# A change to a kernel

A Trainium2 kernel in Tile. Each change is traced through the code before it is run; then its result is given, and at the end why.

## The inputs

From the reference program:

~~~python
D_MODEL = 1024
BATCH = 1
SEQ = 256
DEPTH = 2
CONV_CH = D_MODEL // 2
CONV_WIDTH = 31
DIFF_QK_DIM = 64
DIFF_V_DIM = 2 * DIFF_QK_DIM
DIFF_HEADS = D_MODEL // 256
MOBA_HEAD_DIM = 64
MOBA_HEADS = D_MODEL // 128
MOBA_BLOCK = 256
MOBA_TOPK = 3
MOBA_Q_CHUNK = 32
ATTN_Q_BLOCK = 128
D_FF = 4 * D_MODEL
ROPE_THETA = 10000.0
N_BRANCHES = 3
LN_EPS = 1e-5
NEG = -1e30
DEEPNORM_ALPHA = (2.0 * DEPTH) ** 0.25
DEEPNORM_BETA = (8.0 * DEPTH) ** -0.25
COLS_CONV = 2 * CONV_CH
COLS_DIFF_QK = 2 * DIFF_HEADS * DIFF_QK_DIM
COLS_DIFF_V = DIFF_HEADS * DIFF_V_DIM
COLS_MOBA = MOBA_HEADS * MOBA_HEAD_DIM
COLS_GATE = N_BRANCHES * D_MODEL
IN_COLS = COLS_CONV + 2 * COLS_DIFF_QK + COLS_DIFF_V + 3 * COLS_MOBA + COLS_GATE
DEPTH_2 = 1
N_HEADS = 8
HEAD_DIM = 64
ATTN_WIDTH = N_HEADS * HEAD_DIM
KV_RANK = 128
IDX_HEADS = 8
IDX_DIM = 64
TOPK_MAX = 256
Q_BLOCK = 128
CHUNK = 128
GMLP_GROUPS = 4
GMLP_GROUP_DIM = 128
GMLP_WIDTH = GMLP_GROUPS * GMLP_GROUP_DIM
NUM_BUCKETS = 32
def setup_inputs(seed=0):
    out = dict(first_inputs(seed))
    for name, value in second_inputs(seed + 1).items():
        if name != "x":
            out[name + "_2"] = value
    return out
def setup_inputs(seed=0):
    import zlib
    import numpy as np
    out = dict(_drawn_inputs(seed))
    spreads = {}
    factors = {'b_gate': 5.037,
     'conv_b': 4.14,
     'conv_ln_g': 10.295,
     'conv_ln_b': 4.185,
     'lam_q1': 5.681,
     'lam_k1': 2.8,
     'lam_q2': 3.899,
     'lam_k2': 5.542,
     'diff_subln_g': 4.717,
     'b_ff1': 3.237,
     'kv_norm_g_2': 64.0,
     'ln_v_g_2': 162.52,
     'ln_v_b_2': 63.808,
     'b_spatial_2': 143.972,
     'norm1_g_2': 3.248,
     'norm2_g_2': 16.386,
     'router_group_b_2': 20.917,
     'router_expert_b_2': 50.815,
     'final_norm_g_2': 200.0,
     'rel_bias_2': 5.256}
    for name, (base, spread) in spreads.items():
        noise = np.random.default_rng([zlib.crc32(name.encode()), seed]).standard_normal(out[name].shape)
        drawn = base * np.exp(spread * noise) if base else spread * noise
        out[name] = __import__('jax').numpy.asarray(drawn.astype(out[name].dtype))
    for name, factor in factors.items():
        out[name] = (out[name] * factor).astype(out[name].dtype)
    return out
~~~

## The kernel

This version passes the check below. Parts that the changes do not touch are left out, as marked.

~~~python
import math
from contextlib import ExitStack
import numpy as np
import concourse.bass as bass
import concourse.tile as tile
from concourse import mybir
from concourse._compat import with_exitstack
F32 = mybir.dt.float32
F32R = mybir.dt.float32r
BF16 = mybir.dt.bfloat16
I32 = mybir.dt.int32
AF = mybir.ActivationFunctionType
OP = mybir.AluOpType
AX = mybir.AxisListType.X
PSUM = bass.MemoryType.PSUM
T = 256
D = 1024
DEPTH = 2
NEG = -1e30
ALPHA = (2.0 * DEPTH) ** 0.25
CAP = 64
NE = 32
def _tm(w):
    k, n = w.shape
    kk = 2048 // n
    return [w[i * kk * 128:(i + 1) * kk * 128].reshape(kk, 128, n).transpose(1, 0, 2).reshape(128, 2048)
            for i in range(k // (128 * kk))]
def _fm(w):
    k, n = w.shape
    nk = k // 128
    nt = 2048 // (nk * 128)
    out = []
    for i in range(n // (128 * nt)):
        b = w[:, i * nt * 128:(i + 1) * nt * 128].reshape(nk, 128, nt, 128)
        out.append(b.transpose(1, 2, 0, 3).reshape(128, 2048))
    return out
def _rope_perm():
    cols = []
    for bank in range(2):
        for half in range(2):
            for m in range(4):
                base = (bank * 4 + m) * 64 + half * 32
                cols.extend(range(base, base + 32))
    return np.array(cols)
_O1 = dict(ca=0, cg=512, dq=1024, dk=1536, dv=2048, mq=2560, mk=3072, mv=3584, g=4096)
_O2 = dict(q=0, ckv=512, qi=640, ki=1152, wi=1216, u=1224, v=1736, ga=2248, gb=3272)
def _stream(p):
    rp = _rope_perm()
    units = []
    def put(pieces):
        for i in range(0, len(pieces), 2):
            units.append(np.concatenate(pieces[i:i + 2], axis=1))
    for l in range(DEPTH):
        w = p["w_in"][l]
# ... lines 55 to 68 left out
        for i in range(9):
            if i < 8:
                put((_fm if i else _tm)(f1[:, i * 512:(i + 1) * 512]))
            if i:
                put(_tm(f2[(i - 1) * 512:i * 512]))
# ... lines 74 to 87 left out
    for u in units:
        _UNITS.append((off, u.shape[1] // 1024))
        off += u.size
    return np.concatenate([u.reshape(-1) for u in units])
_UNITS = []
def _experts(p):
    g, u, d = (p[k][0] for k in ("w_gate_2", "w_up_2", "w_down_2"))
    gu = np.concatenate([g.reshape(NE, 8, 128, 256), u.reshape(NE, 8, 128, 256)], axis=3)
    gu = gu.transpose(0, 2, 1, 3).reshape(NE, 128, 4096)
    dn = d.reshape(NE // 2, 2, 2, 128, 1024).transpose(0, 3, 1, 2, 4).reshape(NE // 2, 128, 4096)
    return gu, dn
_COLS = {}
def _colpack(p, second):
    parts, off = [], 0
    def put(name, a):
        nonlocal off
        full = np.zeros((128, a.shape[1]), np.float32)
        full[:a.shape[0]] = a
        parts.append(full)
        _COLS[name] = off
        off += a.shape[1]
    fm = lambda v: v.reshape(-1, 128).T
    for l in range(0 if second else DEPTH):
        put(f"bg{l}", fm(p["b_gate"][l]))
        put(f"cw{l}", p["conv_w"][l][:, 0].reshape(31, 4, 128).transpose(2, 1, 0).reshape(128, 124))
# ... lines 113 to 116 left out
        put(f"bf1{l}", fm(p["b_ff1"][l]))
    if not second:
        put("rel", p["rel_bias_2"])
        return np.concatenate(parts, axis=1)
    put("wuk", p["w_uk_2"][0].reshape(128, 512))
    put("wuv", p["w_uv_2"][0].reshape(128, 512))
    put("wsp", p["w_spatial_2"][0].transpose(2, 0, 1).reshape(128, 512))
    rw = np.concatenate([p["router_group_w_2"][0], p["router_expert_w_2"][0]], axis=1)
    put("rw", rw.reshape(8, 128, 36).transpose(1, 0, 2).reshape(128, 288))
# ... lines 126 to 128 left out
_SECOND = ("kvg", "rb", "rw", "wuk", "wuv", "wsp")
_ROWS = {}
def _rowpack(p):
    parts, off = [], 0
    def put(name, a):
        nonlocal off
        parts.append(a.reshape(-1))
        _ROWS[name] = (off, a.size)
        off += a.size
# ... lines 138 to 151 left out
def _t5_bucket(n):
    nf = np.maximum(n, 1).astype(np.float32)
    large = 16 + (np.log(nf / np.float32(16)) / np.float32(np.log(8.0)) * np.float32(16)).astype(np.int32)
    return np.where(n < 16, n, np.minimum(large, 31))
_CONS = {}
def _constpack():
    parts, off = [], 0
    def put(name, a):
        nonlocal off
        full = np.zeros((128, a.shape[1]), np.float32)
        full[:a.shape[0]] = a
        parts.append(full)
        _CONS[name] = off
        off += a.shape[1]
    put("id", np.eye(128, dtype=np.float32))
    i = np.arange(128)
    put("mneg", np.where(i[None, :] > i[:, None], np.float32(NEG), np.float32(0)))
    put("tri", (i[:, None] < i[None, :]).astype(np.float32))
    put("tril", (i[:, None] <= i[None, :]).astype(np.float32))
    pos = np.arange(T, dtype=np.float32)
    inv = (np.float32(10000.0) ** (-np.arange(0, 64, 2, dtype=np.float32) / np.float32(64))).astype(np.float32)
    ang = (pos[:, None] * inv[None, :]).astype(np.float32)
    cos, sin = np.cos(ang).T, np.sin(ang).T
    put("cos", np.tile(cos, (4, 1)).astype(np.float32))
    put("sin", np.tile(sin, (4, 1)).astype(np.float32))
    put("iota", np.tile(np.arange(64, dtype=np.float32)[None], (128, 1)))
    put("desc", np.tile((64 - np.arange(32, dtype=np.float32))[None], (128, 1)))
    m = np.arange(384)
    buck = _t5_bucket(np.maximum(255 - m, 0))
    put("buck", (np.arange(32)[:, None] == buck[None, :]).astype(np.float32))
    return np.concatenate(parts, axis=1)
def _pack(inputs):
    p = {k: np.asarray(v) for k, v in inputs.items()}
    x = p["x"][0]
    gu, dn = _experts(p)
    return {
        "ws": _stream(p),
        "wgu": gu,
        "wdn": dn,
        "cols": _colpack(p, False),
        "cols2": _colpack(p, True),
        "rows": _rowpack(p),
        "cons": _constpack(),
        "xt": x.reshape(2, 128, D).transpose(1, 0, 2).reshape(128, 2048),
        "xf": x.T.reshape(8, 128, T).transpose(1, 0, 2).reshape(128, 2048),
    }
@with_exitstack
def net_kernel(ctx: ExitStack, tc: tile.TileContext, ws, wgu, wdn, cols, cols2, rows, cons, xt, xf, out, dbg=None):
    nc = tc.nc
    V, S, G, PE, SP = nc.vector, nc.scalar, nc.gpsimd, nc.tensor, nc.sync
    dbg = dbg or (lambda name, ap: None)
    cp = ctx.enter_context(tc.tile_pool(name="cp", bufs=1))
    wrp = ctx.enter_context(tc.tile_pool(name="wrp", bufs=3))
    sp = ctx.enter_context(tc.tile_pool(name="sp", bufs=2))
    early = ExitStack()
    wsp = early.enter_context(tc.tile_pool(name="wsp", bufs=5))
    bp = early.enter_context(tc.tile_pool(name="bp", bufs=1))
    pools = {"u": early.enter_context(tc.tile_pool(name="up", bufs=17))}
    pp = ctx.enter_context(tc.tile_pool(name="pp", bufs=2, space=PSUM))
    def U(name, dt=F32):
        return pools["u"].tile([128, 1024], dt, tag="u", name=name)
    def B(name, tag, dt=F32):
        return pp.tile([128, 512], dt, tag="tm" if tag == "tm" else "w", name=name, bufs=4)
    def sm(name, n, dt=F32, bufs=None):
        size, nb = next(c for c in ((96, 16), (384, 8), (512, 6)) if n <= c[0])
        t = sp.tile([128, size], dt, tag=f"s{size}", name=name, bufs=nb)
        return t[:, :n]
    CW, NW = cons.shape[1], cols.shape[1]
    ct = cp.tile([128, CW], F32, name="ct")
    pt = bp.tile([128, NW], F32, name="pt")
    X0 = [U("x0"), U("x0")]
    wt = cp.tile([128, 1], F32, name="wt")
    G.memset(wt, 0.0)
    S.activation(wt, wt, AF.Tanh)
    def con(name, n):
        return ct[:, _CONS[name]:_CONS[name] + n]
    par2 = []
    def col(name, i=0, n=1):
        o = _COLS[name] + i
        if name in _SECOND:
            t = par2[o // 1024]
            return t[:, o % 1024:o % 1024 + n]
        return pt[:, o:o + n]
    ident = con("id", 128)
    identb = cp.tile([128, 128], BF16, name="identb")
    mneg3 = bp.tile([128, 384], BF16, name="mneg3")
    expo = cp.tile([128, 16], F32, name="expo")
    epsd = cp.tile([128, 2], F32, name="epsd")
    def row(name, tile_ap=None):
        o, n = _ROWS[name]
        t = U("row") if tile_ap is None else tile_ap
        SP.dma_start(t[:, :n], bass.AP(tensor=rows.tensor, offset=rows.offset + o, ap=[[0, 128], [1, n]]))
        return t[:, :n]
    def rstd(var, eps, n, scale=None):
        a = sm("rs_a", 16)
        if scale is None:
            V.tensor_scalar(a[:, :n], var, eps, None, op0=OP.add)
        else:
            V.tensor_scalar(a[:, :n], var, scale, eps, op0=OP.mult, op1=OP.add)
        r = sm("rs_r", 16, bufs=4)
        G.tensor_tensor(r[:, :n], a[:, :n], expo[:, :n], op=OP.pow)
        return r[:, :n]
    def rstd_rows(ss, eps):
        r = sm("rs_r", 16)
        G.tensor_tensor(r[:, 1:2], ss, epsd[:, 0:1] if eps == 1e-5 else epsd[:, 1:2], op=OP.add)
        G.tensor_tensor(r[:, 0:1], r[:, 1:2], expo[:, 0:1], op=OP.pow)
        return r[:, 0:1]
    def row32(name):
        r = row(name)
        S.activation(r, r, AF.Copy, scale=32.0)
        return r
    sources = [(bass.AP(tensor=ws.tensor, offset=ws.offset + o, ap=[[n * 1024, 128], [1, n * 1024]]), n)
               for o, n in _UNITS]
    ND = len(sources)
    for p in range(NE // 2):
        sources += [(wgu[2 * p], 4), (wgu[2 * p + 1], 4), (wdn[p], 4)]
    qmap = [(u, r) for u in range(ND) for r in range(sources[u][1])]
    raws, quarts, last_low = {}, {}, []
    LA = 2
    NX = 5
    def load(u):
        if u < len(sources) and u not in raws:
            n = sources[u][1]
            pool = pools["x"] if u >= ND and (u - ND) % (3 + NX) > 2 else wrp
            t = pool.tile([128, 4096], F32, tag="raw", name="raw")
            if u > 1:
                SP.dma_start(t[:, :n * 1024], sources[u][0])
            else:
                for r in range(n):
                    if u == 0 and r % 2 == 0:
                        SP.dma_start(X0[r // 2], xf[:, r * 512:(r + 2) * 512])
                    SP.dma_start(t[:, r * 1024:(r + 1) * 1024], sources[u][0][:, r * 1024:(r + 1) * 1024])
            if u == 1:
                SP.dma_start(ct, cons)
                SP.dma_start(pt, cols)
            raws[u] = t
    def ahead(u):
        for i in range(u + 1):
            if i < ND + 3 or "x" in pools:
                load(i)
    def split(q):
        if q in quarts or q >= len(qmap):
            return
        u, r = qmap[q]
        ahead(u)
        raw = raws[u][:, r * 1024:(r + 1) * 1024]
        wh = wsp.tile([128, 1024], F32R, tag="wh", name="wh")
        wl = wsp.tile([128, 1024], F32R, tag="wl", name="wl")
        S.activation(wh, raw, AF.Copy)
        i = V.tensor_tensor(wl, raw, wh.bitcast(F32), op=OP.subtract)
        if q == 3:
            last_low.append(i)
        quarts[q] = (wh, wl)
    state = {"q": 0}
    def quarter():
        q = state["q"]
        state["q"] += 1
        ahead(qmap[q][0] + 2)
        for i in range(LA + 1):
            split(q + i)
        return quarts.pop(q)
    def expert_raw(i):
        ahead(ND + i + 2 + NX)
        return raws[ND + i]
    def split2(h, l, src, scale=None):
        if scale is None:
            S.activation(h, src, AF.Copy)
            V.tensor_tensor(l, src, h.bitcast(F32), op=OP.subtract)
        else:
            S.activation(h, src, AF.Copy, scale=scale)
            V.scalar_tensor_tensor(l, src, scale, h.bitcast(F32), op0=OP.mult, op1=OP.subtract)
    class FM:
        def __init__(self, n, name):
            self.H = [U(name + "h", F32R) for _ in range(n)]
            self.L = [U(name + "l", F32R) for _ in range(n)]
        def h(self, k):
            return self.H[k // 4][:, (k % 4) * 256:(k % 4 + 1) * 256]
        def l(self, k):
            return self.L[k // 4][:, (k % 4) * 256:(k % 4 + 1) * 256]
    def mm3(o, lh, ll, rh, rl, first, last):
        PE.matmul(o, lh, rh, start=first, stop=False)
        PE.matmul(o, lh, rl, start=False, stop=False)
        PE.matmul(o, ll, rh, start=False, stop=last)
    def dense_fm(x, nt, nk, done, side=None):
        per = 1024 // (nk * 128)
        bank = None
        for q in range(nt // per):
            wh, wl = quarter()
            for j in range(per):
                n = q * per + j
                if n % 2 == 0:
                    bank = B("fm", "fm")
                o = bank[:, (n % 2) * 256:(n % 2 + 1) * 256]
                for k in range(nk):
                    c = (j * nk + k) * 128
                    mm3(o, wh[:, c:c + 128], wl[:, c:c + 128], x.h(k), x.l(k), k == 0, k == nk - 1)
                if n % 2 == 1 or n == nt - 1:
                    done(bank, n // 2)
            if side:
                side()
    def tm_tile(x, banks, t, k, wh, wl, first, last):
        s = slice(t * 128, (t + 1) * 128)
        for j, b in enumerate(banks):
            c = slice(j * 512, (j + 1) * 512)
            PE.matmul(b, x.h(k)[:, s], wh[:, c], start=first, stop=False)
            PE.matmul(b, x.h(k)[:, s], wl[:, c], start=False, stop=False)
            PE.matmul(b, x.l(k)[:, s], wh[:, c], start=False, stop=last)
    def dense_v(x, done, side=None, tags="tm", late=None):
        banks = [B("tm", tags), B("tm", tags)]
        qs = [quarter() for _ in range(4)]
        def go(t, ks, which, first, last):
            s = slice(t * 128, (t + 1) * 128)
            for i, k in enumerate(ks):
                c = slice((k % 2) * 512, (k % 2 + 1) * 512)
                for j, (xl, wl) in enumerate(which):
                    PE.matmul(banks[t], (x.l(k) if xl else x.h(k))[:, s], qs[k // 2][wl][:, c],
                              start=first and i + j == 0,
                              stop=last and i == len(ks) - 1 and j == len(which) - 1)
        lo, hi = range(4), range(4, 8)
        if late is None:
            for k in range(8):
                for t in range(2):
                    go(t, [k], [(0, 0), (0, 1), (1, 0)], k == 0, k == 7)
                if side and k in (3, 5):
                    side()
            done(banks[0], 0)
# ... lines 378 to 393 left out
    def dense_rows(x, banks, k0, nk, first, done=None):
        hold = 4 if done else 0
        qs = []
        for k in range(nk):
            w = quarter()
            if k < nk - hold:
                for t in range(2):
                    tm_tile(x, banks[t], t, k0 + k, w[0], w[1], first and k == 0, False)
            else:
                qs.append((k, w))
                tm_tile(x, banks[0], 0, k0 + k, w[0], w[1], first and k == 0, k == nk - 1)
        if done:
            done(0)
            for k, w in qs:
                tm_tile(x, banks[1], 1, k0 + k, w[0], w[1], first and k == 0, k == nk - 1)
            return done(1)
    def norm_rows(z, eps, sums, g, b):
# ... lines 411 to 413 left out
        if sums is None:
            S.activation(dump, z, AF.Square, accum_out=ss)
            r = rstd_rows(ss, eps)
            V.scalar_tensor_tensor(y, z, r, g, op0=OP.mult, op1=OP.mult)
        else:
            nm = sm("nnm", 1)
            V.tensor_scalar(nm, sums[:, 0:1], sums[:, 1:2], -1.0 / D, op0=OP.add, op1=OP.mult)
# ... lines 421 to 425 left out
    def to_fm(xn, t, x, full=None):
        for h in range(2):
            ps = B("tr", "at")
            for kk in range(4):
                k = 4 * h + kk
                src = xn[:, k * 128:(k + 1) * 128] if full is None else xn[h][:, kk * 128:(kk + 1) * 128]
                PE.transpose(ps[:, kk * 128:(kk + 1) * 128], src, ident)
            p3 = ps.rearrange("p (k t) -> p k t", k=4)
            at = lambda a: a.rearrange("p (k t) -> p k t", k=4)[:, :, t * 128:(t + 1) * 128]
            if full is not None:
                if h:
                    V.tensor_copy(at(full[h]), p3)
                else:
                    S.activation(at(full[h]), p3, AF.Copy)
            else:
                split2(at(x.H[h]), at(x.L[h]), p3)
    def scores(qr, kr, m):
        ps = B("sc", "tm")
        pb, c = (m % 2) * 64, (m // 2) * 256
        q = qr[pb:pb + 64, c:c + 256]
        k = kr[pb:pb + 64, c:c + 256]
        PE.matmul(ps[:, 0:128], q[:, 0:128], k[:, 0:128], start=True, stop=False)
        PE.matmul(ps[:, 0:128], identb, mneg3[:, 0:128], start=False, stop=True)
        PE.matmul(ps[:, 128:384], q[:, 128:256], k, start=True, stop=False)
        PE.matmul(ps[:, 128:384], identb, mneg3[:, 128:384], start=False, stop=True)
        return ps
    def softmax(src, sums):
        nm = sm("nm", 2, bufs=4)
        V.tensor_reduce(nm[:, 0:1], src[:, 0:128], AX, OP.max, negate=True)
        V.tensor_reduce(nm[:, 1:2], src[:, 128:384], AX, OP.max, negate=True)
        p = sm("pexp", 384, bufs=4)
        S.activation(p[:, 0:128], src[:, 0:128], AF.Exp, bias=nm[:, 0:1], accum_out=sums[:, 0:1])
        S.activation(p[:, 128:384], src[:, 128:384], AF.Exp, bias=nm[:, 1:2], accum_out=sums[:, 1:2])
        return p
    def probs_t(a):
        ps = B("pt", "at")
        PE.transpose(ps[:, 0:128], a[:, 0:128], ident)
        PE.transpose(ps[:, 128:256], a[:, 128:256], ident)
        PE.transpose(ps[:, 256:384], a[:, 256:384], ident)
        at = sm("aT", 384)
        S.activation(at, ps[:, 0:384], AF.Copy)
        return at
    def pv_fm(o, pb, at, v0, v1):
        PE.matmul(o[pb:pb + 64, 0:128], v0, at[:, 0:128], start=True, stop=True)
        PE.matmul(o[pb:pb + 64, 128:256], v0, at[:, 128:256], start=True, stop=False)
        PE.matmul(o[pb:pb + 64, 128:256], v1, at[:, 256:384], start=False, stop=True)
    def rope_done(dst, cosn, sinn):
        rr = {}
        def f(bank, i):
# ... lines 475 to 486 left out
            if i == 1:
                r4 = rr["t"].rearrange("p (b a t) -> p b a t", b=2, a=2)
                d4 = dst.rearrange("p (b j t) -> p b j t", b=2, j=2)
                for m in range(4):
                    for half in range(2):
                        po = (m % 2) * 64 + half * 32
                        SP.dma_start(d4[po:po + 32, :, m // 2, :], r4[32 * m:32 * m + 32, :, half, :])
        return f
    side_jobs = []
    attn_jobs = []
    def step(jobs):
        if jobs:
            try:
                next(jobs[0])
            except StopIteration:
                jobs.pop(0)
    def pump_attn(n=1):
        for _ in range(n):
            step(attn_jobs)
    def pump(n=1):
        for _ in range(n):
            step(side_jobs)
            step(attn_jobs)
            step(attn_jobs)
    RATES = dict(dq=(0, 2), dk=(3, 0), mv=(2, 4), mq=(0, 4), mk=(2, 2), g1=(2, 4), yb=(2, 4), g2=(2, 4),
                 yc=(0, 4), g0=(2, 4))
    due = [0, 0]
    def pace(name):
        def f():
            for i, jobs in enumerate((side_jobs, attn_jobs)):
                due[i] += RATES[name][i]
                while due[i] >= 2:
                    due[i] -= 2
                    step(jobs)
        return f
    def two(*jobs):
        jobs = list(jobs)
        while jobs:
            for j in list(jobs):
                try:
                    next(j)
                except StopIteration:
                    jobs.remove(j)
                yield
    def drain():
        while side_jobs:
            step(side_jobs)
        while attn_jobs:
            step(attn_jobs)
    cosq = bp.tile([128, 256], F32, name="cosq")
    sinq = bp.tile([128, 256], F32, name="sinq")
    bgh = bp.tile([128, 48], F32, name="bgh")
    clh = bp.tile([128, 16], F32, name="clh")
    lam = bp.tile([128, 2], F32, name="lam")
    sgc = bp.tile([128, 2], F32, name="sgc")
    hpad = bp.tile([128, 4, 286], F32, name="hpad")
# ... lines 543 to 581 left out
    R = [None, None]
    X = FM(2, "x")
    ahead(1)
    for h in range(2):
        V.tensor_copy(X.H[h], X0[h])
# ... lines 587 to 590 left out
    for l in range(DEPTH):
# ... lines 592 to 594 left out
        def take_v(dst):
            def f(bank, t):
                S.activation(dst[:, t * 512:(t + 1) * 512], bank, AF.Copy)
            return f
# ... lines 599 to 661 left out
        def take_a(bank, i):
            S.activation(asb[:, i * 512:(i + 1) * 512], bank, AF.Copy, scale=0.5)
        def take_g(bank, i):
            th = sm("cth", 512)
            S.activation(th, bank, AF.Tanh, scale=0.5)
            V.scalar_tensor_tensor(hpad[:, 2 * i:2 * i + 2, 30:286], th.rearrange("p (a t) -> p a t", a=2), 1.0,
                                   asb[:, i * 512:(i + 1) * 512].rearrange("p (a t) -> p a t", a=2),
                                   op0=OP.add, op1=OP.mult)
        dense_fm(x, 4, 8, take_a)
        dense_fm(x, 4, 8, take_g)
        def conv_job(l=l, ya=ya):
# ... lines 673 to 682 left out
            for t in range(2):
                ps = B("ct", "at")
                for c in range(4):
                    PE.transpose(ps[:, c * 128:(c + 1) * 128],
                                 acc[:, c * 256 + t * 128:c * 256 + (t + 1) * 128], ident)
                st = sm("cst", 6)
                V.bn_stats(st, ps)
                mv = sm("cmv", 2)
                V.bn_aggr(mv, st)
                r = rstd(mv[:, 1:2], 1e-5, 1)
                V.tensor_scalar(cn[:, t * 512:(t + 1) * 512], ps, mv[:, 0:1], r, op0=OP.subtract, op1=OP.mult)
                yield
            for hp in range(2):
# ... lines 696 to 712 left out
                yield
        side_jobs.append(conv_job())
        dense_fm(x, 4, 8, rope_done(dq, cosq, sinq), pace("dq"))
        dense_fm(x, 4, 8, rope_done(dk, cosk, sink), pace("dk"))
        attn_jobs.append(two(diff_job(0), diff_job(1)))
        dense_v(x, take_v(vm), pace("mv"))
        mq, mk = U("mq"), U("mk")
# ... lines 720 to 722 left out
        def moba_job(part, mq=mq, mk=mk, vm=vm, yc=yc, obm=obm):
            for h in range(part, 8, 2):
# ... lines 725 to 743 left out
                yield
        attn_jobs.append(two(moba_job(0), moba_job(1)))
        m = [U("m"), U("m")]
        M = None
        for bi, (br, y) in enumerate(((1, yb), (2, yc), (0, ya))):
            gt = [U("gt"), U("gt")]
            def take_gate(bank, i, gt=gt, br=br):
                for a in range(2):
                    n = 2 * i + a
                    S.activation(gt[n // 4][:, (n % 4) * 256:(n % 4 + 1) * 256], bank[:, a * 256:(a + 1) * 256],
                                 AF.Tanh, scale=0.5, bias=bgh[:, l * 24 + br * 8 + n:l * 24 + br * 8 + n + 1])
            dense_fm(x, 8, 8, take_gate, pace(("g1", "g2", "g0")[bi]))
            if bi < 2:
                while len(attn_jobs) > 1 - bi:
                    pump_attn()
            else:
                drain()
                M = FM(2, "M")
            def take_y(bank, i, gt=gt, bi=bi):
                g = gt[i // 2][:, (i % 2) * 512:(i % 2 + 1) * 512]
                d = m[i // 2][:, (i % 2) * 512:(i % 2 + 1) * 512]
                if bi == 0:
                    V.scalar_tensor_tensor(d, g, 1.0, bank, op0=OP.add, op1=OP.mult)
                else:
                    V.scalar_tensor_tensor(g, g, 1.0, bank, op0=OP.add, op1=OP.mult)
                    V.tensor_tensor(d, d, g, op=OP.add)
                if bi == 2:
                    s = slice((i % 2) * 512, (i % 2 + 1) * 512)
                    split2(M.H[i // 2][:, s], M.L[i // 2][:, s], d, scale=0.5)
            dense_fm(y, 8, 4, take_y, pace(("yb", "yc", "yc")[bi]))
        banks = [[B("acc", "tm") for _ in range(2)] for _ in range(2)]
        if l == 0:
            R = [U("r"), U("r")]
            for t in range(2):
                SP.dma_start(R[t], xt[:, t * 1024:(t + 1) * 1024])
        X = FM(2, "x")
        g1, b1, bf = row32(f"l1g{l}"), row(f"l1b{l}"), row(f"bf2{l}")
# ... lines 781 to 788 left out
            def rest():
                to_fm(xn, t, X)
                R[t] = U("r")
                G.tensor_tensor(R[t], xn, bf, op=OP.add)
# ... lines 793 to 799 left out
        for i in range(9):
            if i < 8:
                nh = FM(1, "hid")
                def take_h(bank, j, nh=nh, i=i):
                    r = sm("hr", 512)
                    for a in range(2):
                        n = i * 4 + 2 * j + a
                        S.activation(r[:, a * 256:(a + 1) * 256], bank[:, a * 256:(a + 1) * 256], AF.Relu,
                                     bias=col(f"bf1{l}", n))
                    V.tensor_tensor(r, r, r, op=OP.mult)
                    s = slice(j * 512, (j + 1) * 512)
                    split2(nh.H[0][:, s], nh.L[0][:, s], r)
                if i == 0:
                    pre = U("pre")
                    def take_pre(bank, t, pre=pre):
                        S.activation(pre[:, t * 512:(t + 1) * 512], bank, AF.Copy)
                    dense_v(X, take_pre, tags="w", late=late)
                    for j in range(2):
# ... lines 818 to 822 left out
                        take_h(bank, j)
                else:
                    dense_fm(X, 4, 8, take_h)
            if i and i < 8:
                dense_rows(hid, banks, 0, 4, i == 1)
            if i < 8:
                hid = nh
        last = l == DEPTH - 1
        if last:
            par2.extend([U("p2a"), U("p2b")])
            SP.dma_start(par2[0], cols2[:, 0:1024])
            SP.dma_start(par2[1][:, :cols2.shape[1] - 1024], cols2[:, 1024:])
        X = FM(2, "x")
        g2, b2 = row32(f"l2g{l}"), row(f"l2b{l}")
        n1r = row32("n1g") if last else None
        def ln2(t, banks=banks, X=X, R=R, g2=g2, b2=b2, n1r=n1r):
            z, zs = U("z"), sm("zs", 2)
            for h in range(2):
                c = slice(h * 512, (h + 1) * 512)
                V.scalar_tensor_tensor(z[:, c], R[t][:, c], ALPHA, banks[t][h], op0=OP.mult, op1=OP.add,
                                       accum_out=zs[:, h:h + 1])
            R[t] = norm_rows(z, 1e-5, zs, g2, b2)
            xn = R[t] if n1r is None else norm_rows(R[t], 1e-6, None, n1r, None)
            if t:
                return lambda: to_fm(xn, t, X)
            to_fm(xn, t, X)
# ... lines 849 to 851 left out
    wsm = U("wsm")
    V.tensor_tensor(wsm[:, 0:512].rearrange("p (g i) -> p g i", g=4), col("wsp", 0, 512).rearrange("p (g i) -> p g i", g=4),
                    con("tril", 128)[:, None, :].to_broadcast([128, 4, 128]), op=OP.mult)
    band = [U("band") for _ in range(2)]
    bandv = [b.rearrange("p (h c) -> p h c", c=128) for b in band]
    for part in range(2):
        S.dma_start(bandv[part], tabd[:, :, part * 128:(part + 1) * 128].rearrange("h p c -> p h c"))
    bandv.append(bandv[0])
    def gelu2(dst, src, n):
        a = sm("ge1", 512)[:, :n]
        b = sm("ge2", 512)[:, :n]
        S.activation(b, src, AF.Copy)
        S.activation(a, src, AF.Square)
        V.tensor_scalar(a, a, 0.044715, 1.0, op0=OP.mult, op1=OP.add)
        V.tensor_tensor(a, a, b, op=OP.mult)
        S.activation(a, a, AF.Tanh, scale=math.sqrt(2.0 / math.pi))
        V.scalar_tensor_tensor(dst, a, 1.0, b, op0=OP.add, op1=OP.mult)
    lvg, lvb, bsr = row("lvg"), row("lvb"), row("bs")
    vn = U("vn")
    def take_gv(bank, t):
        v = sm("gv", 512)
        gelu2(v, bank, 512)
        st = sm("cst", 6)
        V.bn_stats(st, v)
        mv = sm("cmv", 2)
        V.bn_aggr(mv, st)
        r = rstd(mv[:, 1:2], 1e-6, 1, scale=0.25)
        rh = sm("rh", 1)
# ... lines 880 to 886 left out
    witm = cp.tile([128, 16], F32, name="witm")
    Kh, v2 = U("Kh"), U("v2")
    def take_ck(bank, i):
        S.activation(ckf, bank[:, 0:256], AF.Copy)
        S.activation(kif[0:64], bank[0:64, 256:512], AF.Copy)
        S.activation(kif[64:128], bank[0:64, 256:512], AF.Copy)
        S.activation(wif[64:72], bank[64:72, 256:512], AF.Copy)
    dense_fm(x, 2, 8, take_ck)
    def ckv_job():
        ps = B("ck", "at")
# ... lines 897 to 910 left out
        ps = B("ck", "at")
# ... lines 912 to 921 left out
        for t in range(2):
# ... lines 923 to 925 left out
            yield
    side_jobs.append(ckv_job())
    qif, qf = U("qif"), U("qf")
    selm = bp.tile([128, 384], BF16, name="selm")
    def take_to(dst, scale=1.0):
        def f(bank, i):
            S.activation(dst[:, i * 512:(i + 1) * 512], bank, AF.Copy, scale=scale)
        return f
    dense_fm(x, 4, 8, take_to(qif), lambda: pump(2))
    drain()
    def index_job():
        acc = U("iacc")[:, :384]
        for h in range(8):
# ... lines 939 to 946 left out
            for t, cc in ((0, slice(0, 128)), (1, slice(128, 384))):
                w = witm[:, t * 8 + h:t * 8 + h + 1]
                if h == 0:
                    V.tensor_scalar(acc[:, cc], rl[:, cc], w, None, op0=OP.mult)
                else:
                    V.scalar_tensor_tensor(acc[:, cc], rl[:, cc], w, acc[:, cc], op0=OP.mult, op1=OP.add)
            yield
# ... lines 954 to 963 left out
        yield
    side_jobs.append(index_job())
    dense_fm(x, 4, 8, take_to(qf, 0.125), lambda: pump(3))
    uf = U("uf")
    def take_u(bank, i):
        gelu2(uf[:, i * 512:(i + 1) * 512], bank, 512)
# ... lines 970 to 1021 left out
    side_jobs.insert(0, gmlp_job())
    side_jobs.append(attn2_job())
    m = [U("m"), U("m")]
    for bi, y in enumerate((yb2, ya2)):
        gt = [U("gt"), U("gt")]
        def take_gate2(bank, i, gt=gt):
            S.activation(gt[i // 2][:, (i % 2) * 512:(i % 2 + 1) * 512], bank, AF.Tanh, scale=0.5)
        dense_fm(x, 8, 8, take_gate2, lambda: pump(4))
        if bi == 1:
            drain()
            M = FM(2, "M")
        def take_y2(bank, i, gt=gt, bi=bi):
            g = gt[i // 2][:, (i % 2) * 512:(i % 2 + 1) * 512]
            d = m[i // 2][:, (i % 2) * 512:(i % 2 + 1) * 512]
            if bi == 0:
                V.scalar_tensor_tensor(d, g, 1.0, bank, op0=OP.add, op1=OP.mult)
            else:
                V.scalar_tensor_tensor(g, g, 1.0, bank, op0=OP.add, op1=OP.mult)
                V.tensor_tensor(d, d, g, op=OP.add)
                s = slice((i % 2) * 512, (i % 2 + 1) * 512)
                split2(M.H[i // 2][:, s], M.L[i // 2][:, s], d, scale=0.5)
        dense_fm(y, 8, 4, take_y2, lambda: pump(4) if bi == 0 else None)
    banks = [[B("acc", "tm") for _ in range(2)] for _ in range(2)]
    n2r = row32("n2g")
# ... lines 1046 to 1074 left out
    arena, used = cp.tile([128, 900], F32, name="arena"), [0]
    def tiny(name, n=64):
        o = used[0]
        used[0] += n
        return arena[:, o:o + n]
    def b32(ap, n):
        return ap[:, :, None].to_broadcast([128, 2, n])
    def first_max(vals, n, name):
        mx = tiny(name + "m", 2)
        V.tensor_reduce(mx, vals, AX, OP.max)
        c = tiny(name + "c", 2 * n).rearrange("p (t c) -> p t c", t=2)
        V.tensor_tensor(c, vals, b32(mx, n), op=OP.is_equal)
        V.tensor_tensor(c, c, con("desc", n)[:, None, :].to_broadcast([128, 2, n]), op=OP.mult)
        m2 = tiny(name + "n", 2)
        V.tensor_reduce(m2, c, AX, OP.max)
        oh = tiny(name + "o", 2 * n).rearrange("p (t c) -> p t c", t=2)
        V.tensor_tensor(oh, c, b32(m2, n), op=OP.is_equal)
        return mx, oh
# ... lines 1093 to 1109 left out
    V.tensor_tensor(dd, m2, m1, op=OP.subtract)
    S.activation(dd, dd, AF.Exp)
    den = tiny("den", 2)
    V.scalar_tensor_tensor(den, dd, 1.0, gs, op0=OP.add, op1=OP.mult)
    c1, c2 = tiny("c1", 2), tiny("c2", 2)
    V.reciprocal(c1, den)
    V.tensor_tensor(c2, c1, dd, op=OP.mult)
    comb = tiny("comb", 64).rearrange("p (t c) -> p t c", t=2)
    cb2 = tiny("cb2", 64).rearrange("p (t c) -> p t c", t=2)
    V.tensor_tensor(comb, o1, b32(c1, 32), op=OP.mult)
    V.tensor_tensor(cb2, o2, b32(c2, 32), op=OP.mult)
    V.tensor_tensor(comb, comb, cb2, op=OP.add)
    sel = tiny("sel", 64).rearrange("p (t c) -> p t c", t=2)
    V.tensor_tensor(sel, o1, o2, op=OP.add)
    selb = cp.tile([128, 64], BF16, name="selb").rearrange("p (t c) -> p t c", t=2)
    V.tensor_copy(selb, sel)
    trib = cp.tile([128, 128], BF16, name="trib")
    V.tensor_copy(trib, con("tri", 128))
    oneb = cp.tile([128, 128], BF16, name="oneb")
    V.memset(oneb, 1.0)
    psn = B("pos", "at")
    PE.matmul(psn[:, 0:32], trib, selb[:, 0], start=True, stop=True)
    PE.matmul(psn[:, 32:64], trib, selb[:, 1], start=True, stop=False)
    PE.matmul(psn[:, 32:64], oneb, selb[:, 0], start=False, stop=True)
    PE.matmul(psn[:, 64:96], oneb, selb[:, 0], start=True, stop=False)
    PE.matmul(psn[:, 64:96], oneb, selb[:, 1], start=False, stop=True)
    pos = psn[:, 0:64].rearrange("p (t c) -> p t c", t=2)
    posm = tiny("posm", 64).rearrange("p (t c) -> p t c", t=2)
    V.scalar_tensor_tensor(posm, pos, 1.0, sel, op0=OP.add, op1=OP.mult)
    V.tensor_scalar(posm, posm, -1.0, None, op0=OP.add)
    cov = cp.tile([128, 64], F32, name="cov").rearrange("p (t c) -> p t c", t=2)
    V.scalar_tensor_tensor(cov, pos, float(CAP), comb, op0=OP.is_ge, op1=OP.mult)
    cmax = tiny("cmax", 1)
    V.tensor_reduce(cmax, psn[:, 64:96], AX, OP.max)
    cmi = cp.tile([128, 1], I32, name="cmi")
    V.tensor_copy(cmi, cmax)
    cparts = cp.tile([128, 2, 3, 32], BF16, name="cparts")
    ch = tiny("ch", 64).rearrange("p (t c) -> p t c", t=2)
    V.tensor_scalar(ch, comb, 0.5, None, op0=OP.mult)
    for i in range(3):
        V.tensor_copy(cparts[:, :, i, :], ch)
        if i < 2:
            V.tensor_tensor(ch, ch, cparts[:, :, i, :], op=OP.subtract)
    early.close()
    pools["x"] = ctx.enter_context(tc.tile_pool(name="wrx", bufs=NX, reuse_waits="tile"))
    pools["u"] = ctx.enter_context(tc.tile_pool(name="up2", bufs=9, reuse_waits="tile"))
    ahead(ND + 2 + NX)
    hH = [U("hH", F32R), U("hH", F32R)]
    hL = [U("hL", F32R), U("hL", F32R)]
    for t in range(2):
        for h in range(2):
            s = slice(h * 512, (h + 1) * 512)
            split2(hH[t][:, s], hL[t][:, s], hm[t][h])
    def gather(g):
        sr = sm("sr", 512, F32R)
        for t in range(2):
            V.tensor_tensor(sr[:, t * 256:(t + 1) * 256].rearrange("p (e s) -> p e s", e=4),
                            con("iota", 64)[:, None, :].to_broadcast([128, 4, 64]),
                            posm[:, t, g * 4:(g + 1) * 4][:, :, None].to_broadcast([128, 4, 64]), op=OP.is_equal)
        sb = sm("sb", 512, BF16)
        G.tensor_copy(sb, sr.bitcast(F32))
        xg = [U("xg"), U("xg")]
        for k2 in range(4):
            ps = B("ga", "at")
            for kk in range(2):
                c = slice((k2 * 2 + kk) * 128, (k2 * 2 + kk + 1) * 128)
                o = ps[:, kk * 256:(kk + 1) * 256]
                for t in range(2):
                    PE.matmul(o, hH[t][:, c], sr[:, t * 256:(t + 1) * 256], start=t == 0, stop=False)
                    PE.matmul(o, hL[t][:, c], sr[:, t * 256:(t + 1) * 256], start=False, stop=t == 1)
            dst = xg[k2 // 2][:, (k2 % 2) * 512:(k2 % 2 + 1) * 512]
            if k2 % 2:
                V.tensor_copy(dst, ps)
            else:
                S.activation(dst, ps, AF.Copy)
            yield
        pc = B("cs", "at")
        for p2 in range(2):
            for t in range(2):
                PE.matmul(pc[:, p2 * 6:(p2 + 1) * 6], sb[:, t * 256 + p2 * 128:t * 256 + (p2 + 1) * 128],
                          cparts[:, t, :, g * 4 + p2 * 2:g * 4 + p2 * 2 + 2], start=t == 0, stop=t == 1)
        cs = sm("cs", 2)
        for a in range(2):
            V.tensor_reduce(cs[a * 64:(a + 1) * 64, :],
                            pc[a * 64:(a + 1) * 64, 0:12].rearrange("p (q i a) -> p q a i", q=2, a=2)[:, :, a, :],
                            AX, OP.add)
        pst = B("pst", "at", BF16)
        for p2 in range(2):
            for t in range(2):
                PE.transpose(pst[:, p2 * 256 + t * 128:p2 * 256 + (t + 1) * 128],
                             sb[:, t * 256 + p2 * 128:t * 256 + (p2 + 1) * 128], identb)
        st = sm("st", 512, F32R)
        S.activation(st, pst, AF.Copy)
        G_[g] = (xg, cs, st)
    NP = NE // 2
    G_, HF = {}, {}
    def gate_up(p):
        xg, cs, st = G_[p // 2]
        p2 = p % 2
        w = [expert_raw(3 * p), expert_raw(3 * p + 1)]
        ps = B("gu", "fm")
        for k in range(8):
            for a in range(2):
                c = (k % 4) * 256 + (p2 * 2 + a) * 64
                PE.matmul(ps[a * 64:(a + 1) * 64], xg[k // 4][:, c:c + 64], w[a][:, k * 512:(k + 1) * 512],
                          start=k == 0, stop=k == 7)
            if k % 2:
                pump()
        th = sm("mth", 256)
        S.activation(th, ps[:, 0:256], AF.Tanh, scale=0.5)
        V.scalar_tensor_tensor(th, th, 1.0, ps[:, 0:256], op0=OP.add, op1=OP.mult)
        V.scalar_tensor_tensor(th, th, cs[:, p2:p2 + 1], ps[:, 256:512], op0=OP.mult, op1=OP.mult)
        HF[p] = th
    def turn(p):
        th = HF[p]
        ps = B("ht", "at")
        for c in range(2):
            PE.transpose(ps[:, c * 128:(c + 1) * 128], th[:, c * 128:(c + 1) * 128], ident)
        hf = sm("hf", 256)
        S.activation(hf, ps[:, 0:256], AF.Copy)
        HF[p] = hf
    def down(p):
        w, hf, st = expert_raw(3 * p + 2), HF.pop(p), G_[p // 2][2]
        for half in range(2):
            ps = B("dn", "fm")
            for c in range(2):
                for a in range(2):
                    o = (2 * a + c) * 1024 + half * 512
                    PE.matmul(ps[a * 64:(a + 1) * 64], hf[:, c * 128 + a * 64:c * 128 + (a + 1) * 64], w[:, o:o + 512],
                              start=c == 0, stop=c == 1)
            oh, ol = sm("oh", 512, F32R), sm("ol", 512, F32R)
            split2(oh, ol, ps)
            for t in range(2):
                lh = st[:, (p % 2) * 256 + t * 128:(p % 2) * 256 + (t + 1) * 128]
                PE.matmul(yb4[t][half], lh, oh, start=False, stop=False)
                PE.matmul(yb4[t][half], lh, ol, start=False, stop=p == NP - 1)
    side_jobs.append(gather(0))
    drain()
    fr = row32("fng")
    for p in range(NP):
        if p % 2 == 1 and p + 1 < NP:
            side_jobs.append(gather(p // 2 + 1))
        gate_up(p)
        drain()
        if p:
            down(p - 1)
        turn(p)
    down(NP - 1)
    rv = nc.values_load(cmi[0:1, 0:1], min_val=0, max_val=T)
    with tc.If(rv >= CAP + 1):
        pso = B("cvt", "at")
        for t in range(2):
            PE.transpose(pso[0:32, t * 128:(t + 1) * 128], cov[:, t, :], ident)
        cvt = sm("cvt", 256)
        V.tensor_copy(cvt[0:32], pso[0:32, 0:256])
        hF = [U("hF"), U("hF")]
        for t in range(2):
            h2 = U("h2")
            V.tensor_tensor(h2, hH[t].bitcast(F32), hL[t].bitcast(F32), op=OP.add)
            for h in range(2):
                ps = B("tr", "at")
                for kk in range(4):
                    PE.transpose(ps[:, kk * 128:(kk + 1) * 128], h2[:, (h * 4 + kk) * 128:(h * 4 + kk + 1) * 128], ident)
                V.tensor_copy(hF[h].rearrange("p (k t) -> p k t", k=4)[:, :, t * 128:(t + 1) * 128],
                              ps.rearrange("p (k t) -> p k t", k=4))
        covd = tc.dram_tile([32, 256], F32, name="covd")
        SP.dma_start(covd[:, :], cvt[0:32])
        with tc.For_i(0, NE // 2, 1) as i:
            wd = wrp.tile([128, 4096], F32, tag="raw", name="wdo")
            SP.dma_start(wd, wdn[bass.ds(i, 1)].rearrange("o p c -> p (o c)"))
            for a in range(2):
                w = wrp.tile([128, 4096], F32, tag="raw", name="wgo")
                SP.dma_start(w, wgu[bass.ds(i * 2 + a, 1)].rearrange("o p c -> p (o c)"))
                ce = sm("ce", 2)
                with nc.allow_non_contiguous_dma(reason="one column"):
                    SP.dma_start(ce, covd[bass.ds(i * 2 + a, 1)].rearrange("o (t p) -> p (o t)", p=128))
                psg, psu = B("ovg", "fm"), B("ovu", "fm")
                for f in range(2):
                    for dst, o in ((psg, 0), (psu, 256)):
                        for k in range(8):
                            PE.matmul(dst[:, f * 256:(f + 1) * 256],
                                      w[:, k * 512 + o + f * 128:k * 512 + o + (f + 1) * 128],
                                      hF[k // 4][:, (k % 4) * 256:(k % 4 + 1) * 256], start=k == 0, stop=k == 7)
                th = sm("oth", 512)
                S.activation(th, psg, AF.Tanh, scale=0.5)
                V.scalar_tensor_tensor(th, th, 1.0, psg, op0=OP.add, op1=OP.mult)
                V.scalar_tensor_tensor(th, th, 0.5, psu, op0=OP.mult, op1=OP.mult)
                for t in range(2):
                    for half in range(2):
                        ps = B("ovd", "at")
                        for c in range(2):
                            o = (2 * a + c) * 1024 + half * 512
                            PE.matmul(ps, th[:, c * 256 + t * 128:c * 256 + (t + 1) * 128], wd[:, o:o + 512],
                                      start=c == 0, stop=c == 1)
                        th2 = sm("otd", 512)
                        S.activation(th2, ps, AF.Copy, scale=ce[:, t:t + 1])
                        V.tensor_tensor(yb4[t][half], th2, yb4[t][half], op=OP.add)
    for t in range(2):
        ss = sm("fss", 3)
# ... lines 1309 to 1312 left out
        for h in range(2):
            c = slice(h * 512, (h + 1) * 512)
            y = sm("yout", 512)
            V.scalar_tensor_tensor(y, yb4[t][h], r, fr[:, c], op0=OP.mult, op1=OP.mult)
            (SP if h else S).dma_start(out[0, t * 128:(t + 1) * 128, c], y)
def kernel(**inputs):
    import concourse.bacc as _bacc
# ... lines 1320 to 1323 left out
    for name, a in packed.items():
        a = np.ascontiguousarray(a)
        arrays[f"in_{name}"] = a
        args.append(nc.dram_tensor(f"in_{name}", a.shape, mybir.dt.from_np(a.dtype), kind="ExternalInput").ap())
    args.append(nc.dram_tensor("out_0", (1, T, D), F32, kind="ExternalOutput").ap())
# ... lines 1329 to 1333 left out
~~~

## The check

Each version is built for the chip and then run in the instruction-level simulator with its race detector on. The run must end, and the outputs must be finite and agree with the reference within bounds. A version can fail by a data race, a semaphore race, a deadlock, NaN or inf, wrong values, a read of memory that it has not written, or a refusal by the build. The simulator fills memory that was never written with NaN and refuses most reads of bytes that still belong to an earlier tile. Tile gives a tile its slot at its first write; tiles of one tag take their slots in the order in which the code first writes them, while other ready work may be reordered; a deadlock over slots is found when the kernel is built.

## Change 1, to the kernel above

~~~diff
--- before.py
+++ after.py
@@ -203,13 +203,12 @@
     cp = ctx.enter_context(tc.tile_pool(name="cp", bufs=1))
     wrp = ctx.enter_context(tc.tile_pool(name="wrp", bufs=3))
     sp = ctx.enter_context(tc.tile_pool(name="sp", bufs=2))
-    early = ExitStack()
-    wsp = early.enter_context(tc.tile_pool(name="wsp", bufs=5))
-    bp = early.enter_context(tc.tile_pool(name="bp", bufs=1))
-    pools = {"u": early.enter_context(tc.tile_pool(name="up", bufs=17))}
+    wsp = ctx.enter_context(tc.tile_pool(name="wsp", bufs=5))
+    bp = ctx.enter_context(tc.tile_pool(name="bp", bufs=1))
+    up = ctx.enter_context(tc.tile_pool(name="up", bufs=17))
     pp = ctx.enter_context(tc.tile_pool(name="pp", bufs=2, space=PSUM))
     def U(name, dt=F32):
-        return pools["u"].tile([128, 1024], dt, tag="u", name=name)
+        return up.tile([128, 1024], dt, tag="u", name=name)
     def B(name, tag, dt=F32):
         return pp.tile([128, 512], dt, tag="tm" if tag == "tm" else "w", name=name, bufs=4)
     def sm(name, n, dt=F32, bufs=None):
@@ -263,17 +262,14 @@
     sources = [(bass.AP(tensor=ws.tensor, offset=ws.offset + o, ap=[[n * 1024, 128], [1, n * 1024]]), n)
                for o, n in _UNITS]
     ND = len(sources)
-    for p in range(NE // 2):
-        sources += [(wgu[2 * p], 4), (wgu[2 * p + 1], 4), (wdn[p], 4)]
     qmap = [(u, r) for u in range(ND) for r in range(sources[u][1])]
     raws, quarts, last_low = {}, {}, []
     LA = 2
-    NX = 5
+    NU0, NU1 = 3, 5
     def load(u):
-        if u < len(sources) and u not in raws:
+        if u < ND and u not in raws:
             n = sources[u][1]
-            pool = pools["x"] if u >= ND and (u - ND) % (3 + NX) > 2 else wrp
-            t = pool.tile([128, 4096], F32, tag="raw", name="raw")
+            t = wrp.tile([128, 4096], F32, tag="raw", name="raw")
             if u > 1:
                 SP.dma_start(t[:, :n * 1024], sources[u][0])
             else:
@@ -287,8 +283,7 @@
             raws[u] = t
     def ahead(u):
         for i in range(u + 1):
-            if i < ND + 3 or "x" in pools:
-                load(i)
+            load(i)
     def split(q):
         if q in quarts or q >= len(qmap):
             return
@@ -307,12 +302,31 @@
         q = state["q"]
         state["q"] += 1
         ahead(qmap[q][0] + 2)
+        if qmap[q][0] + 2 >= ND:
+            ahead_x(4 * (qmap[q][0] + 3 - ND))
         for i in range(LA + 1):
             split(q + i)
         return quarts.pop(q)
-    def expert_raw(i):
-        ahead(ND + i + 2 + NX)
-        return raws[ND + i]
+    xsrc = []
+    for p in range(NE // 2):
+        xsrc += [wgu[2 * p + a][:, r * 1024:(r + 1) * 1024] for r in range(4) for a in range(2)]
+        xsrc += [wdn[p][:, r * 1024:(r + 1) * 1024] for r in range(4)]
+    ring = ["r"] * 12 + ["u"] * NU0 + ["wh", "wl"] * 5 + ["u"] * NU1
+    xq = []
+    def ahead_x(n):
+        while len(xq) < min(n, len(xsrc)):
+            i = len(xq)
+            j = i % len(ring)
+            if ring[j] == "r":
+                if j % 4 == 0:
+                    state["raw"] = wrp.tile([128, 4096], F32, tag="raw", name="rawx")
+                t = state["raw"][:, (j % 4) * 1024:(j % 4 + 1) * 1024]
+            elif ring[j] == "u":
+                t = U("rawx")
+            else:
+                t = wsp.tile([128, 1024], F32, tag=ring[j], name="rawx")
+            SP.dma_start(t, xsrc[i])
+            xq.append(t)
     def split2(h, l, src, scale=None):
         if scale is None:
             S.activation(h, src, AF.Copy)
@@ -1150,10 +1164,6 @@
         V.tensor_copy(cparts[:, :, i, :], ch)
         if i < 2:
             V.tensor_tensor(ch, ch, cparts[:, :, i, :], op=OP.subtract)
-    early.close()
-    pools["x"] = ctx.enter_context(tc.tile_pool(name="wrx", bufs=NX, reuse_waits="tile"))
-    pools["u"] = ctx.enter_context(tc.tile_pool(name="up2", bufs=9, reuse_waits="tile"))
-    ahead(ND + 2 + NX)
     hH = [U("hH", F32R), U("hH", F32R)]
     hL = [U("hL", F32R), U("hL", F32R)]
     for t in range(2):
@@ -1206,12 +1216,12 @@
     def gate_up(p):
         xg, cs, st = G_[p // 2]
         p2 = p % 2
-        w = [expert_raw(3 * p), expert_raw(3 * p + 1)]
         ps = B("gu", "fm")
         for k in range(8):
             for a in range(2):
                 c = (k % 4) * 256 + (p2 * 2 + a) * 64
-                PE.matmul(ps[a * 64:(a + 1) * 64], xg[k // 4][:, c:c + 64], w[a][:, k * 512:(k + 1) * 512],
+                PE.matmul(ps[a * 64:(a + 1) * 64], xg[k // 4][:, c:c + 64],
+                          xq[12 * p + k // 2 * 2 + a][:, (k % 2) * 512:(k % 2 + 1) * 512],
                           start=k == 0, stop=k == 7)
             if k % 2:
                 pump()
@@ -1229,13 +1239,13 @@
         S.activation(hf, ps[:, 0:256], AF.Copy)
         HF[p] = hf
     def down(p):
-        w, hf, st = expert_raw(3 * p + 2), HF.pop(p), G_[p // 2][2]
+        hf, st = HF.pop(p), G_[p // 2][2]
         for half in range(2):
             ps = B("dn", "fm")
             for c in range(2):
                 for a in range(2):
-                    o = (2 * a + c) * 1024 + half * 512
-                    PE.matmul(ps[a * 64:(a + 1) * 64], hf[:, c * 128 + a * 64:c * 128 + (a + 1) * 64], w[:, o:o + 512],
+                    PE.matmul(ps[a * 64:(a + 1) * 64], hf[:, c * 128 + a * 64:c * 128 + (a + 1) * 64],
+                              xq[12 * p + 8 + 2 * a + c][:, half * 512:(half + 1) * 512],
                               start=c == 0, stop=c == 1)
             oh, ol = sm("oh", 512, F32R), sm("ol", 512, F32R)
             split2(oh, ol, ps)
@@ -1244,6 +1254,7 @@
                 PE.matmul(yb4[t][half], lh, oh, start=False, stop=False)
                 PE.matmul(yb4[t][half], lh, ol, start=False, stop=p == NP - 1)
     side_jobs.append(gather(0))
+    ahead_x(len(ring))
     drain()
     fr = row32("fng")
     for p in range(NP):
@@ -1253,6 +1264,7 @@
         drain()
         if p:
             down(p - 1)
+        ahead_x(12 * p + 8 + len(ring))
         turn(p)
     down(NP - 1)
     rv = nc.values_load(cmi[0:1, 0:1], min_val=0, max_val=T)
~~~

### Trace

1. The diff by hunk.
- Pools: `early` goes. `wsp`, `bp` and `up` (17 slots, tag "u") are entered on `ctx` and stay open, and `U` draws from `up`.
- `sources` loses the expert entries, so `ND` covers all of it. `load` always uses `wrp` (3 slots, tag "raw"), and `ahead` loses its guard.
- `quarter` gains `ahead_x(4 * (u + 3 - ND))`. New names are `xsrc`, `ring`, `xq` and `ahead_x`, which write tags "raw", "u", "wh" and "wl".
- `early.close()`, `wrx`, `up2` and `ahead(ND + 2 + NX)` go.
- `gate_up` and `down` read `xq` tiles in place of `w`.
- `ahead_x(len(ring))` precedes the first drain, and `ahead_x(12 * p + 8 + len(ring))` follows `down(p - 1)`.

2. Space. `cp`, `wrp`, `sp`, `wsp`, `bp` and `up` were already open together before the removed `early.close()`, with the same bufs. The closed region was then refilled by 5x16 KiB and 9x4 KiB. Now nothing refills it and no tag has a larger tile: rawx on "raw" is 16 KiB, and on "u", "wh" and "wl" 4 KiB. There is no growth to sum.

3. Indices. Does each matmul read the bytes that `w` gave? `xsrc` runs per pair: r outer, a inner, so entry 12p+2r+a is `wgu[2p+a]`, columns 1024r onward. The old read was `w[a][:, k*512:(k+1)*512]`. With r = k//2 the offset is (k%2)*512 and the entry is 12p + k//2*2 + a, which is the new text. For k=7, a=1 the entry is 12p+7, columns 512:1024, old columns 3584:4096. For down, the old o = (2a+c)*1024 + half*512 becomes entry 12p+8+2a+c, offset half*512. The values match. Operands stay F32 against F32 with 512 columns, and the output partitions are unchanged.

4. Is an `xq` entry appended before each read? Before the loop 30 exist; gate_up(0) reads 0..7. After p=0 there are 38; gate_up(1) reads 12..19, down(0) reads 8..11. After p=1, 50; gate_up(2) reads 24..31. After p=12, 182; down(12) reads 152..155. After p=13, min(194,192)=192; gate_up(15) reads 180..187 and down(15) 188..191. Every read has a DMA earlier in the code.

5. Early expert loads. In unit ND-2, `ahead` has loaded ND-1, then `ahead_x(4)` opens one raw tile: slots hold ND-2, ND-1 and x0..3, with ND-3 fully split in earlier quarters. In unit ND-1, `ahead_x(8)` opens the next, needing ND-2, whose splits precede that first quarter. Entries 0..7 have `ring[j] == "r"`, so "u" and "wh" are not touched while dense code needs them. The third tile, 8..11, comes after all weights have been split. Closed.

6. "wh"/"wl". Five slots each; ring positions 15..24 hold five of each. Dense wh/wl tiles have their last readers before `ahead_x(30)` in code, as `split` refuses `q >= len(qmap)`. Entry 45 reuses entry 15's slot; it is asked for after p=1, where gate_up(1) has read 12..19. Closed.

7. Tag "u", 17 slots. Does the expert phase fit? Live are hH 2, hL 2, fr 1, rawx 3+5=8, and xg. During gate_up(1), gather(1) writes its two xg tiles while gate_up(1) still reads group 0's two. The sum is 4+1+8+4 = 17, exactly full. The removed pool of 9 held the same 4+1+4, which agrees. For a middle trip, p=7: gather(4) runs beside group 3's reads, and group 2's xg had its last read in gate_up(5). Again 17.

8. Can order within "u" close a cycle? rawx entries added after trip p go up to 12p+37, so they need entries up to 12p+7. Of these, 12p..12p+7 are read by gate_up(p) and 12p-4..12p-1 by down(p-1), both earlier in code. For p=1, entries 42..44 replace 12..14, already read. So every u rawx gets its slot from code above it, and the next xg is not held behind a tile awaiting that xg.
At the start: hH and hL, then 8 rawx after `hm` has been split, then xg(0), then fr: 15. Older U tiles, such as `par2`, `band` and `wsm`, serve the phase before the old close; the rms2 lines that build `hm` are left out, but the printed last use of `hm` is the `split2` loop, ahead of `ahead_x(30)`.

9. Tag "raw" has one coarser unit: a tile holds four entries and frees only when all four are read. Can the limit cut a tile? 12p+38 mod 30 runs 8, 20, 2, 14, 26. The value 2 occurs at p=2, 7 and 12. At p=2 the limit is 62, so entries 60 and 61 open a raw tile. The three live raw tiles are 30..33, 34..37 and 38..41. Entries 32 and 33 are read by down(2), which stands after gate_up(3). So the earlier rule "all predecessors read" fails here: entry 60's DMA waits for a later instruction.

10. Does that wait become a cycle? down(2) needs 32..35, loaded below entry 62, plus hf from turn(2) and st. gate_up(3), before it on PE, needs 36..43, loaded after p=0 and p=1, and xg of group 1. gather(2), pumped in gate_up(3), needs u slots, free by step 7. None of these issues a DMA on SP behind entry 60. The next SP entries, 62..73, come after down(2). So even if SP stalls at entry 60, PE reaches down(2), tile 30..33 is freed and entry 60 goes. p=7 (tile 120..123 waiting on 90..93) and p=12 (180..183 on 150..153) behave alike. There is no cycle; only delay.

11. Partial writes. The tile opened at 60 gets 60..61 in one call and 62..63 in the next; `state["raw"]` keeps it and no other raw tile is opened between. Its readers touch only their own quarter. The DMA completion waits are tracked by Tile, so the Trainium skill's DMA warning that one queue does not order dependent DMAs does not bite: the old readers are PE, and they release the slot before the new DMA.

12. Removed waits. `reuse_waits="tile"` ordered new pools over closed memory; the memory is no longer re-cut, so ordinary slot releases cover it.

13. The overflow block. hF 2 and h2 take u slots after every rawx and xg read is done in code: 4+1+2+2 at most. wd and two w tiles take three raw slots, all freed by down(15), before `tc.If`. PSUM and the yb4 accumulation are unchanged. The left-out tail is not judged.

14. Names. Nothing printed still uses `pools`, `expert_raw` or `NX`; `state` exists before `ahead_x` runs, and `xq` is filled from the first late quarter on.

15. Weighing. No fault follows. The riskiest access is the raw tile opened at entry 60, closed by down(2) depending on no DMA behind it; next is the exactly full "u" tag, closed by 17 = 4+1+8+4. What remains is the chance of a hidden live U tile. Forecast: it passes.

Verdict before the run: it passes the check (chance of passing: 86 in 100).

### Result

The version passed the check.

## Why change 1 passed

A near version deadlocked:

~~~text
DeadlockException: Deadlock detected!
Tile cs_11744 (needed by I-11745, InstMatmult from kernel.py::1199) is waiting for a slot of tag 'w' of pool 'pp' (bufs=4); all of that tag's slots are held by ga_11688, ga_11702, ga_11716, ga_11730.
Tile xg_11686 (needed by I-11697, InstActivation from kernel.py::1194) is waiting for a slot of tag 'u' of pool 'up' (bufs=17); all of that tag's slots are held by hH_11098, hH_11099, hL_11100, hL_11101, rawx_11451, rawx_11453, rawx_11455, rawx_11457, rawx_11588, rawx_11590, rawx_11592, rawx_11666, rawx_11668, rawx_11670, rawx_11672, rawx_11674, row_11172.
[cut]
~~~

From that version to this one:

~~~diff
--- before.py
+++ after.py
@@ -1217,5 +1217,4 @@
         xg, cs, st = G_[p // 2]
         p2 = p % 2
-        ahead_x(12 * p + len(ring))
         ps = B("gu", "fm")
         for k in range(8):
@@ -1256,4 +1255,5 @@
                 PE.matmul(yb4[t][half], lh, ol, start=False, stop=p == NP - 1)
     side_jobs.append(gather(0))
+    ahead_x(len(ring))
     drain()
     fr = row32("fng")
@@ -1265,4 +1265,5 @@
         if p:
             down(p - 1)
+        ahead_x(12 * p + 8 + len(ring))
         turn(p)
     down(NP - 1)
~~~

The weak point is the full tag "u" while the next gather runs: 4 hH/hL, 1 row, 4 xg and 8 rawx make 17. `ahead_x(12 * p + 8 + len(ring))` after `down(p - 1)` keeps rawx at 8. The limit 12p+38 replaces entries up to 12p+7, all read earlier in code, so the unread window is 30 entries, one turn of `ring`, with eight "u" places.

The near version asked `ahead_x(12 * p + len(ring))` at the head of `gate_up(p)`, before `down(p - 1)` had read 12p-4 to 12p-1. Its window reached 34 entries. The message lists 12 rawx, in id groups of 4, 3 and 5. That fits p=5 (likely): 56..59, 72..74 and 85..89.

With 4 hH/hL and 1 row, all 17 slots were taken, and `xg_11686` had none. The four ga banks could not be copied out, so "w" stayed full and `cs_11744` waited. By the stated order of first writes within a tag, the dn banks of `down(4)` come after these, yet `down(4)` is what frees 56..59. That closes the cycle.

At that gather the passing version has asked only for entries up to 85, so 56..59, 72..74 and 85 make 8. The order rule comes from the check's text, the holders from the message, the counts from the code.

On a chip. No chip run of this version is shown, and a pass in the simulator leaves that open.

The trace in hindsight. Steps 7 and 8 decided it: 4+1+8+4 = 17, and each "u" rawx replaces an entry read earlier in code. The near run confirms that this margin is real, since four more rawx left no slot for the next xg. Step 15 ranked the raw tile opened at entry 60 above the "u" tag, while the near version broke on "u" and "w". The pass settles for the build that the wait of entry 60 on `down(2)` in steps 9 and 10 closes no cycle, and that no hidden live U tile closes a cycle over the tag; a tile that only delayed the next xg would also have passed. Step 12 rested on an assumption about `reuse_waits`, and step 8 partly on left-out lines before `hm`. Whether the overflow block of step 13 ran is not shown.

To carry over. When a prefetch ring shares a slot tag with working tiles, count the unread window at each request against the reads that stand before it in code. A request moved ahead of the last reader of the entries it replaces can take the slots that reader's own chain needs.
